# A change to a kernel

A Trainium2 kernel in Tile. Each change is traced through the code before it is run; then its result is given, and at the end why.

## The inputs

From the reference program:

~~~python
D_MODEL = 1024
BATCH = 1
SEQ = 4096
DEPTH = 1
DEC_BATCH = 1
DEC_SEQ = 32
PAST_LEN = 4096
CHUNK = 64
WINDOW = 128
D_MIX = D_MODEL
ATTN_WIDTH = D_MIX // 2
GLA_WIDTH = D_MIX - ATTN_WIDTH
HEAD_DIM = 64
N_HEADS = ATTN_WIDTH // HEAD_DIM
N_KV_HEADS = 2
GQA_GROUP = N_HEADS // N_KV_HEADS
ROT_DIM = HEAD_DIM // 4
ROPE_THETA = 500000.0
GLA_HEADS = 4
GLA_DV = GLA_WIDTH // GLA_HEADS
GLA_DK = GLA_DV // 2
GLA_RANK = 16
GATE_TAU = 16.0
NORM_EPS = 1e-6
IN_SIZES = (N_HEADS * HEAD_DIM, N_KV_HEADS * HEAD_DIM, N_KV_HEADS * HEAD_DIM, ATTN_WIDTH,
            GLA_HEADS * GLA_DK, GLA_HEADS * GLA_DK, GLA_WIDTH, GLA_WIDTH, GLA_RANK)
D_IN = sum(IN_SIZES)
kernel_name = 'hymba_swa_sink_gla_streaming_step'
_drawn_inputs = setup_inputs
def setup_inputs(seed: int = 0) -> dict:
    key = jax.random.key(seed)
    ks = jax.random.split(key, 13)
    nrm = jax.random.normal
    f32 = jnp.float32
    return {
        'x_prompt': nrm(ks[0], (BATCH, SEQ, D_MODEL), f32),
        'x_sample': nrm(ks[1], (DEC_BATCH, DEC_SEQ, D_MODEL), f32),
        'cache_k': nrm(ks[2], (DEPTH, DEC_BATCH, WINDOW, N_KV_HEADS, HEAD_DIM), f32),
        'cache_v': nrm(ks[3], (DEPTH, DEC_BATCH, WINDOW, N_KV_HEADS, HEAD_DIM), f32),
        'state_gla': 0.5 * nrm(ks[4], (DEPTH, DEC_BATCH, GLA_HEADS, GLA_DK, GLA_DV), f32),
        'norm_pre_w': 1.0 + 0.01 * nrm(ks[5], (DEPTH, D_MODEL), f32),
        'w_in': nrm(ks[6], (DEPTH, D_MODEL, D_IN), f32) * (D_MODEL ** -0.5),
        'attn_sinks': 0.5 * nrm(ks[7], (DEPTH, N_HEADS), f32),
        'w_gk_up': nrm(ks[8], (DEPTH, GLA_RANK, GLA_HEADS * GLA_DK), f32) * (GLA_RANK ** -0.5),
        'b_gk': 0.1 * nrm(ks[9], (DEPTH, GLA_HEADS * GLA_DK), f32),
        'gla_norm_w': 1.0 + 0.01 * nrm(ks[10], (DEPTH, GLA_DV), f32),
        'w_out': nrm(ks[11], (DEPTH, D_MIX, D_MODEL), f32) * (D_MIX ** -0.5),
        'norm_post_w': 1.0 + 0.01 * nrm(ks[12], (DEPTH, D_MODEL), f32),
    }
def setup_inputs(seed=0):
    import zlib
    import numpy as np
    out = dict(_drawn_inputs(seed))
    spreads = {}
    factors = {'norm_pre_w': 3.659,
     'attn_sinks': 64.0,
     'gla_norm_w': 38.265,
     'norm_post_w': 46.317,
     'cache_k': 8.0,
     'cache_v': 8.0,
     'state_gla': 3.75}
    for name, (base, spread) in spreads.items():
        noise = np.random.default_rng([zlib.crc32(name.encode()), seed]).standard_normal(out[name].shape)
        drawn = base * np.exp(spread * noise) if base else spread * noise
        out[name] = __import__('jax').numpy.asarray(drawn.astype(out[name].dtype))
    for name, factor in factors.items():
        out[name] = (out[name] * factor).astype(out[name].dtype)
    return out
~~~

## The kernel

This version passes the check below. Parts that the changes do not touch are left out, as marked.

~~~python
from contextlib import ExitStack
import concourse.bass as bass
import concourse.tile as tile
from concourse import mybir
from concourse.masks import make_identity
from concourse._compat import with_exitstack
F32 = mybir.dt.float32
BF16 = mybir.dt.bfloat16
U8 = mybir.dt.uint8
F32R = mybir.dt.float32r
I32 = mybir.dt.int32
AF = mybir.ActivationFunctionType
ALU = mybir.AluOpType
AX = mybir.AxisListType
PSUM = bass.MemoryType.PSUM
DRAM = bass.MemoryType.DRAM
P = 128
D = 1024
KC = D // P
SEQ = 4096
# ... lines 21 to 27 stand in the diff
@with_exitstack
def hybrid_kernel(
    ctx: ExitStack,
    tc: tile.TileContext,
    x: bass.AP,
    xT: bass.AP,
    w_in: bass.AP,
    w_out: bass.AP,
    npre: bass.AP,
    npost: bass.AP,
    gnw: bass.AP,
    bgk: bass.AP,
    wup: bass.AP,
    sinks: bass.AP,
    ckT: bass.AP,
    cv: bass.AP,
    state: bass.AP,
# ... lines 45 to 51 stand in the diff
    nsp: bass.AP,
    nks: bass.AP,
    nvs: bass.AP,
    nss: bass.AP,
):
    nc = tc.nc
    T = SEQ + NS
    NBLK = SEQ // TB
    LAST = NBLK - 1
    SB = NBLK // 2
    XB = TB + NS
    wp = ctx.enter_context(tc.tile_pool(name="wp", bufs=1))
    cp = ctx.enter_context(tc.tile_pool(name="cp", bufs=1))
    xp = ctx.enter_context(tc.tile_pool(name="xp", bufs=6))
    sp = ctx.enter_context(tc.tile_pool(name="sp", bufs=3))
    wk = ctx.enter_context(tc.tile_pool(name="wk", bufs=1))
    dp = ctx.enter_context(tc.tile_pool(name="dp", bufs=1, space=DRAM))
    pm = ctx.enter_context(tc.tile_pool(name="pm", bufs=4, space=PSUM))
    pc = ctx.enter_context(tc.tile_pool(name="pc", bufs=4, space=PSUM))
    mixg_d = dp.tile([512, T], F32, name="mixg_d")
    mixa_d = dp.tile([512, T], F32, name="mixa_d")
    rs_d = dp.tile([T, 1], F32, name="rs_d")
    BUFS = {"A": (2048, 6), "B": (2048, 6), "C": (2048, 6), "D": (2048, 6), "E": (4096, 3), "F": (1024, 10)}
    def tl(tag, shape, name, dt=F32):
        n = 2 if dt == BF16 else 4
        for d_ in shape[1:]:
            n *= d_
        assert n <= BUFS[tag][0], (name, n)
        return wk.tile(shape, dt, name=name, tag=tag, bufs=BUFS[tag][1])
    def mm_bank(name):
        return pm.tile([P, 512], F32, name=name, tag="mm")
    def ch_bank(name):
        return pc.tile([P, 512], F32, name=name, tag="ch")
    nc.scalar.preload_act_table_set("natural_log_exp_and_others")
    npre_sb = cp.tile([P, KC], F32, name="npre_sb")
    nc.sync.dma_start(npre_sb, npre)
    def rsqrt_mean(out, ssum, n, width, tag):
        rows, n_ = ssum.shape
        w_ = sp.tile([P, 4, width], F32, name=f"w_{tag}", tag=f"rw{width}", bufs=2)
        v, l, r0, q = [w_[:rows, j, :n_] for j in range(4)]
        nc.vector.tensor_scalar(v, ssum, 1.0 / n, EPS, op0=ALU.mult, op1=ALU.add)
        nc.scalar.activation(l, v, AF.Ln)
        nc.scalar.activation(r0, l, AF.Exp, scale=-0.5)
        nc.vector.tensor_tensor(q, r0, r0, op=ALU.mult)
        nc.vector.tensor_tensor(q, q, v, op=ALU.mult)
        nc.vector.tensor_scalar(q, q, -0.5, 1.5, op0=ALU.mult, op1=ALU.add)
        nc.vector.tensor_tensor(out, r0, q, op=ALU.mult)
    def split(hi, lo, src, eng=None):
        nc.scalar.activation(hi, src, AF.Copy)
        (eng or nc.vector).tensor_tensor(lo, src, hi.bitcast(F32), op=ALU.subtract)
    def split_w(hi, lo, st, scale):
        nc.scalar.activation(hi, st, AF.Copy, scale=scale)
        nc.vector.scalar_tensor_tensor(lo, st, scale, hi.bitcast(F32), op0=ALU.mult, op1=ALU.subtract)
    def stage():
        return xp.tile([P, 2 * XB], F32, name="xst", tag="xst", bufs=3)
    def wa_tiles(pre):
        return [[wp.tile([P, 512], F32R, name=f"{pre}a{k}{s}", tag=f"wa{k}{s}") for s in "hl"] for k in range(KC)]
    def wb_tiles(pre):
        return [[wp.tile([P, 768], F32R, name=f"{pre}b{k}{s}", tag=f"wb{k}{s}") for s in "hl"] for k in range(KC)]
    def load_x(blk, pre, srcs):
        nt = XB if (blk == SB and pre != "o") else TB
        t0 = blk * TB
        hs, ls = [], []
        for h in range(KC // 2):
            st = stage()[:, : 2 * nt].rearrange("p (c t) -> p c t", t=nt)
            src = srcs[h // 2][h % 2 * 2 * P : (h % 2 * 2 + 2) * P].rearrange("(c p) t -> p c t", p=P)
            nc.sync.dma_start(st[:, :, :TB], src[:, :, t0 : t0 + TB])
            if nt == XB:
                nc.sync.dma_start(st[:, :, TB:], src[:, :, SEQ:T])
            hi = xp.tile([P, 2, XB], F32R, name=f"{pre}xh", tag="xh")
            lo = xp.tile([P, 2, XB], F32R, name=f"{pre}xl", tag="xl")
            split(hi[:, :, :nt], lo[:, :, :nt], st, nc.gpsimd)
# ... lines 124 to 126 left out
    def stack_tile(pre):
        t_ = tl("E", [P, KC, P], f"{pre}stk", F32R)
        nc.gpsimd.memset(t_.bitcast(F32), 0.0)
        return t_
    def stack_sample(pre, hs, ls):
        t_ = stack_tile(pre)
        for k in range(KC):
            nc.gpsimd.tensor_copy(t_[:, k, 0:NS], hs[k][:, TB:XB].bitcast(F32))
            nc.gpsimd.tensor_copy(t_[:, k, NS : 2 * NS], ls[k][:, TB:XB].bitcast(F32))
        return t_
    def load_stack(pre, srcs):
        t_ = stack_tile(pre)
        for h in range(2):
            st = stage()[:, : 4 * NS].rearrange("p (c t) -> p c t", t=NS)
            nc.sync.dma_start(st, srcs[h][:, SEQ:T].rearrange("(c p) t -> p c t", p=P))
# ... lines 142 to 151 left out
    def proj_N(pss, w_of, passes_of):
        for k in range(KC):
            passes = passes_of(k)
            cols = 0
            for i, (a, hl) in enumerate(passes):
                for g, ps in enumerate(pss):
                    nc.tensor.matmul(ps, a, w_of(k, hl, g), start=(k == 0 and i == 0),
                                     stop=(k == KC - 1 and i == len(passes) - 1))
                    cols += ps.shape[1]
            yield cols / 2.4
    def tile_passes(hs, ls, t):
        ts_ = slice(t * P, t * P + P)
        return lambda k: ((hs[k][:, ts_], 0), (hs[k][:, ts_], 1), (ls[k][:, ts_], 0))
    def stack_passes(stk):
        return lambda k: ((stk[:, k], 0), (stk[:, k], 1))
    def unstack(outs):
        zs = []
        for o_ in outs:
            wd = o_.shape[1]
# ... lines 171 to 178 left out
    G = {}
    def gla_consts():
        ident = cp.tile([P, P], F32, name="ident")
# ... lines 182 to 204 left out
        for t_ in gts + bd + sbd:
            nc.gpsimd.memset(t_.bitcast(F32), 0.0)
        for t_ in ats:
# ... lines 208 to 212 left out
        G.update(ident=ident, gnw=gnw_sb, bgk=bgk_sb, msk=msk, rst=rst, wu=wu, gts=gts, ats=ats, bd=bd, sbd=sbd, p=Sp, s=Ss, nb=0, nt=0)
# ... lines 214 to 219 left out
        G.update(wa=wa)
    def gla_weights_b():
        wb = wb_tiles("g")
        wc = [wp.tile([P, KC, 272], F32R, name=f"gc{s}", tag=f"wc{s}") for s in "hl"]
# ... lines 224 to 233 left out
        G.update(wb=wb, wc=wc)
    def load_gla(blk):
# ... lines 236 to 238 left out
        for key, t0, n in [("p", blk * TB, TB)] + ([("s", SEQ, NS)] if blk == SB else []):
            ntl, pt = max(1, n // P), min(n, P)
# ... lines 241 to 249 left out
            R = xp.tile([P, min(n, TB)], F32, name="R" + key, tag="R" + key, bufs=1)
# ... lines 251 to 255 left out
    def gla_proj(blk, loaded):
        hs, ls, rss = loaded
        last = blk == SB
        wa, wb, wc = G["wa"], G["wb"], G["wc"]
        keys = [("p", blk * TB, TB)] + ([("s", SEQ, NS)] if last else [])
        cs = []
        for (key, t0, n), (rs, R) in zip(keys, rss):
# ... lines 263 to 273 left out
        for j, nm in ((0, "q"), (1, "k")):
            sc = 0.125 if j == 0 else 1.0
            ps = None
            for c2 in range(2):
                cc = (2 * j + c2) * P
                w_of = lambda k: (wa[k][0][:, cc : cc + P], wa[k][1][:, cc : cc + P])
                if last:
                    ps = mm_bank("psb")
# ... lines 282 to 285 left out
                        nc.vector.scalar_tensor_tensor(qk_tile(c, nm)[:, c2, :n], ps[:, off : off + n], sc, c["R"][:, :n], op0=ALU.mult, op1=ALU.mult)
                        off += n
                else:
                    ps = mm_bank("psb") if ps is None else ps
# ... lines 290 to 298 left out
    def gla_proj_s(blk, loaded):
# ... lines 300 to 302 left out
    def gla_proj_n(c, passes_of):
        wb, wc = G["wb"], G["wc"]
        if True:
            pt = min(c["n"], P)
            c["gl"] = []
            for i in range(max(1, c["n"] // P)):
                pss = [mm_bank("psn") for _ in range(3)]
# ... lines 310 to 333 left out
    def gla_chain(c):
        key, t0, n, qf, kf = c["key"], c["t0"], c["n"], c["q"], c["k"]
        ident, bgk_sb = G["ident"], G["bgk"]
        ntl, pt = max(1, n // P), min(n, P)
# ... lines 338 to 355 left out
        nc.scalar.activation(ta, ta, AF.Exp, scale=-1.0)
        nc.scalar.activation(ta, ta, AF.Ln, bias=1.0)
# ... lines 358 to 370 left out
        nc.scalar.activation(tb, ta, AF.Exp, scale=1.0 / 16)
        nc.scalar.activation(ta, ta, AF.Exp, scale=-1.0 / 16)
        nc.scalar.activation(fm, cm, AF.Exp, scale=1.0 / 16)
# ... lines 374 to 385 left out
        def scores(i):
            tw = slice(i * P, i * P + P)
            at = G["ats"][G["nt"] % 2]
            G["nt"] += 1
            for d_, s_ in zip(bd, (qh, ql)):
                for e_ in range(2):
                    r_ = slice(64 * e_, 64 * e_ + 64)
# ... lines 393 to 401 left out
            kn = tl("F", [P, 256], "kn")
# ... lines 403 to 406 left out
        def outputs(i, at, kn):
            tw = slice(i * P, i * P + P)
# ... lines 409 to 411 left out
            for e_ in range(2):
                r_ = slice(64 * e_, 64 * e_ + 64)
                split(sbd[0][r_, :, e_, :], sbd[1][r_, :, e_, :], Sm[r_])
            pu = ch_bank("pu")[:, :256].rearrange("p (a e) -> p a e", a=2)
            for h in range(4):
                p_, b_ = h // 2, 64 * (h % 2)
                nc.tensor.matmul(pu[b_ : b_ + 64, p_, :], kn[:, h * 64 : (h + 1) * 64], vf[:, h * P : (h + 1) * P], start=True, stop=True)
            Sn = tl("F", [P, 2, P], "Sn")
            nc.vector.tensor_tensor(Sn, pu, Sm, op=ALU.add)
            nc.vector.tensor_tensor(Sn, Sn, el[:, :, i].unsqueeze(2).to_broadcast([P, 2, P]), op=ALU.mult)
            G[key] = Sn
            po = ch_bank("po")
            for p_ in range(2):
                for e_ in range(2):
                    h = 2 * p_ + e_
                    nc.tensor.matmul(po[:, h * P : (h + 1) * P], at[:, h, :], vf[:, h * P : (h + 1) * P], start=(e_ == 0), stop=False)
                for n_, (a_, b_) in enumerate(((qh, sbd[0]), (qh, sbd[1]), (ql, sbd[0]))):
                    nc.tensor.matmul(po[:, 256 * p_ : 256 * p_ + 256], a_[:, p_, tw], b_[:, p_], start=False, stop=(n_ == 2))
            og = tl("A", [P, 512], "og")[:pt]
            nc.scalar.activation(og, po[:pt], AF.Square)
            s4 = sp.tile([P, 4], F32, name="s4", tag="s4", bufs=2)[:pt]
            nc.vector.tensor_reduce(s4, og.rearrange("p (h e) -> p h e", h=4), axis=AX.X, op=ALU.add)
            rh = sp.tile([P, 4], F32, name="rh", tag="rh", bufs=2)[:pt]
            rsqrt_mean(rh, s4, P, 4, "h")
            for h in range(4):
                hs_ = slice(h * P, (h + 1) * P)
                nc.vector.scalar_tensor_tensor(og[:, hs_], po[:pt, hs_], rh[:, h : h + 1], sg[:, hs_], op0=ALU.mult, op1=ALU.mult)
            return og
        mx = tl("E", [P, 4, TB], "mxg")
        def mixT(i, og):
            px = ch_bank("px").rearrange("p (h t) -> p h t", t=P)
            for h in range(4):
                nc.tensor.transpose(px[:, h, :pt], og[:, h * P : (h + 1) * P], ident[:pt, :pt])
            nc.scalar.copy(mx[:, :, i * P : i * P + pt], px[:, :, :pt])
        yield 13000
        a0 = scores(0)
        yield 2500
        if ntl == 2:
            a1 = scores(1)
            yield 1300
        o0 = outputs(0, *a0)
        yield 2600
        if ntl == 2:
            o1 = outputs(1, *a1)
        yield 2600
        mixT(0, o0)
        yield 2600
        if ntl == 2:
            mixT(1, o1)
        nc.sync.dma_start(mixg_d[:, t0 : t0 + n].rearrange("(c p) t -> p c t", p=P), mx[:, :, :n])
        if key == "s":
            nc.sync.dma_start(nss, G["s"])
        elif c["blk"] == LAST:
            nc.sync.dma_start(nsp, G["p"])
    A = {}
    shuf = [(i + 8) % 16 if i < 16 else i for i in range(32)]
    def attn_weights_a():
        wa = wa_tiles("a")
        for k in range(KC):
            st = stage()[:, :512]
            nc.sync.dma_start(st, w_in[k * P : (k + 1) * P, 768:1280])
            split_w(wa[k][0], wa[k][1], st, npre_sb[:, k : k + 1])
        A.update(wa=wa)
    def attn_weights_b():
        wb = wb_tiles("a")
        for k in range(KC):
            for a_, b_ in ((512, 768), (0, 512)):
# ... lines 479 to 493 stand in the diff
            h0 = kb[64 * g : 64 * g + 64, g, 0, off : off + n]
            oth = 64 - 64 * g
            nc.scalar.activation(h0, src, AF.Copy)
# ... lines 497 to 507 stand in the diff
        hs, ls = loaded
        last = blk == SB
        t0 = blk * TB
        wa, wb = A["wa"], A["wb"]
        cs = [dict(key="p", t0=t0, n=TB, off=0, blk=blk, q=[])]
        if last:
            cs.append(dict(key="s", t0=SEQ, n=NS, off=TB, blk=blk, q=[]))
        for c in cs:
            n = c["n"]
            smp = c["key"] == "s"
            small = lambda nm, w_: sp.tile([P, w_], F32, name=nm, tag="s" + nm, bufs=1) if smp else tl("F", [P, TB], nm)
            c["R"], c["RC"], c["RS"] = [small(nm, NS)[:, :n] for nm in ("Ra", "RC", "RS")]
            row_scale(c["t0"], n, c["R"])
            nc.sync.dma_start(c["RC"], cosT[:, c["t0"] : c["t0"] + n])
            nc.sync.dma_start(c["RS"], sinT[:, c["t0"] : c["t0"] + n])
            nc.gpsimd.tensor_tensor(c["RC"], c["RC"], c["R"], op=ALU.mult)
            nc.gpsimd.tensor_tensor(c["RS"], c["RS"], c["R"], op=ALU.mult)
            c["sg"] = small("sg", 4 * NS).rearrange("p (c t) -> p c t", t=NS) if smp else tl("E", [P, 4, TB], "sgT")
        def rot(src, c):
            m, n = src.shape[1], c["n"]
            if n < P:
                raw, sw = [sp.tile([P, 1, NS], F32, name=nm + "s", tag=nm + "s", bufs=2) for nm in ("raw", "sw")]
            else:
                raw, sw = [tl("C", [P, 2, TB], nm)[:, :m, :n] for nm in ("raw", "sw")]
            nc.scalar.copy(raw, src)
            nc.vector.stream_shuffle(sw, raw, shuf)
            nc.gpsimd.tensor_tensor(sw, sw, c["RS"].unsqueeze(1).to_broadcast([P, m, n]), op=ALU.mult)
            nc.vector.tensor_tensor(raw, raw, c["RC"].unsqueeze(1).to_broadcast([P, m, n]), op=ALU.mult)
            nc.vector.tensor_tensor(raw, raw, sw, op=ALU.add)
            return raw
        def use_k(src, c):
            n = c["n"]
            kr = rot(src, c)[:, 0]
            c["kr"] = kr
            kb = wp.tile([P, 2, 2, P + TB], F32R, name="kb", tag="wch" if blk % 2 == (0 if c["key"] == "p" else 1) else "wcl")
            if c["key"] == "s":
# ... lines 544 to 575 stand in the diff
                m, n = src.shape[1], c["n"]
                jj = j
                xa = c["sg"][:, jj : jj + m, :n]
                nc.vector.tensor_tensor(xa, src, c["R"].unsqueeze(1).to_broadcast([P, m, n]), op=ALU.mult)
                e = sp.tile([P, 1, NS], F32, name="eas", tag="raws", bufs=2) if n < P else tl("C", [P, 2, TB], "ea")[:, :m, :n]
                nc.scalar.activation(e, xa, AF.Exp, scale=-1.0)
                nc.scalar.activation(e, e, AF.Ln, bias=1.0)
                nc.scalar.activation(e, e, AF.Exp, scale=-1.0)
                nc.gpsimd.tensor_tensor(xa, xa, e, op=ALU.mult)
            return use
        kvs = [(wb, 512, use_k), (wb, 640, use_v)]
        qs = [(wb, j * P, use_q) for j in range(4)]
        gs = [(wa, j * P, use_g(j)) for j in range(4)]
        pairs = [gs[:2], gs[2:], kvs, qs[:2], qs[2:]] if blk == 0 else [kvs, gs[:2], gs[2:], qs[:2], qs[2:]]
        for pair in pairs:
            if last:
                for w, cc, use in pair:
                    ps = mm_bank("psa")
                    yield from proj_T(ps[:, :XB], lambda k: (w[k][0][:, cc : cc + P], w[k][1][:, cc : cc + P]), hs, ls, XB)
                    for c in cs:
                        use(ps[:, c["off"] : c["off"] + c["n"]].unsqueeze(1), c)
            else:
                ps = mm_bank("psa").rearrange("p (c t) -> p c t", t=TB)
                for j, (w, cc, use) in enumerate(pair):
                    yield from proj_T(ps[:, j], lambda k: (w[k][0][:, cc : cc + P], w[k][1][:, cc : cc + P]), hs, ls, TB)
                if pair is kvs:
                    use_k(ps[:, 0:1], cs[0])
                    use_v(ps[:, 1:2], cs[0])
                else:
                    pair[0][2](ps, cs[0])
# ... lines 606 to 703 stand in the diff
        def store():
            nc.sync.dma_start(mixa_d[:, t0 : t0 + n].rearrange("(c p) t -> p c t", p=P), sgT[:, :, :n])
        units = [(i, g) for i in range(ntl) for g in range(2)]
        return [(scores, transp, values, i, g, store if (i, g) == units[-1] else None, vtransp if g == 0 else None) for i, g in units]
    pipe = []
    def attn_chain(c):
        U = 26400 / 22.5
        first = True
        for unit in (attn_units(c) if c is not None else [None, None]):
            if first and c is not None:
                yield 2 * U
            if unit is not None and unit[6] is not None:
                unit[6](unit[3])
            if unit is not None:
                pipe.append([unit, unit[0](unit[3], unit[4])])
            yield (1 if first and c is not None else 2) * U
            first = False
            if len(pipe) > (2 if unit is not None else 0) and len(pipe[0]) == 3:
                (_, _, val, i, g, store, _), _, pts = pipe.pop(0)
                val(i, g, pts)
                if store is not None:
                    store()
            yield U
            if len(pipe) > (1 if unit is not None else 0) and len(pipe[0 if unit is None else -2]) == 2:
                q = pipe[0 if unit is None else -2]
                q.append(q[0][1](q[0][3], q[0][4], q[1]))
            yield 2 * U
    O = {}
    def out_weights(half):
        if half == 0:
            ones_c = cp.tile([P, 1], F32, name="ones_c")
            nc.vector.memset(ones_c, 1.0)
            O.update(ones=ones_c, w=[None, None])
        O["w"][half] = (wa_tiles, wb_tiles)[half]("o")
        if True:
            for k in range(KC):
                st = stage()[:, :512]
                nc.sync.dma_start(st, w_out[k * P : (k + 1) * P, 512 * half : 512 * half + 512])
                d_ = O["w"][half][k]
                split_w(d_[0][:, :512], d_[1][:, :512], st, G["gnw"] if k >= 4 else O["ones"])
        if half == 1:
            npw = wp.tile([P, D], F32, name="npw", tag="wch")
            nc.sync.dma_start(npw, npost.to_broadcast([P, D]))
            O.update(npw=npw)
    def load_out(blk):
        if blk == NBLK:
            return load_stack("o", (mixa_d, mixg_d))
        return load_x(blk, "o", (mixa_d, mixg_d))
    def out_proj(blk, loaded):
        w, npw = O["w"], O["npw"]
        early = {}
        if blk == 0:
            for i in range(2):
                early[i] = [mm_bank("pso") for _ in range(2)]
                yield from proj_N(early[i][:1], lambda k, hl, g_: w[0][k][hl][:, :512], tile_passes(loaded[0], loaded[1], i))
        smp = blk == NBLK
        pt = NS if smp else P
        for i in range(1 if smp else 2):
            r0 = blk * TB + i * P
            xn = tl("E", [P, D], "xo")[:pt]
            nc.sync.dma_start(xn, x[r0 : r0 + pt])
            pss = early[i] if early else [mm_bank("pso") for _ in range(2)]
            passes = stack_passes(loaded) if smp else tile_passes(loaded[0], loaded[1], i)
            for g in (1,) if early else (0, 1):
                yield from proj_N([pss[g]], lambda k, hl, g_: w[g][k][hl][:, :512], passes)
            if smp:
                pss = unstack(pss)
            s2 = sp.tile([P, 2], F32, name="s2", tag="s2", bufs=2)[:pt]
            yt = [tl("A", [P, 512], "yt")[:pt] for g in range(2)]
            for g in range(2):
                nc.scalar.activation(yt[g], pss[g][:pt], AF.Square, accum_out=s2[:, g : g + 1])
            sm = sp.tile([P, 1], F32, name="sm", tag="sm", bufs=2)[:pt]
            nc.vector.tensor_tensor(sm, s2[:, 0:1], s2[:, 1:2], op=ALU.add)
            rp = sp.tile([P, 1], F32, name="rp", tag="rp", bufs=2)[:pt]
            rsqrt_mean(rp, sm, D, 1, "p")
            for g in range(2):
                gs = slice(512 * g, 512 * g + 512)
                nc.vector.scalar_tensor_tensor(yt[g], pss[g][:pt], rp, npw[:pt, gs], op0=ALU.mult, op1=ALU.mult)
                nc.gpsimd.tensor_tensor(yt[g], yt[g], xn[:, gs], op=ALU.add)
                nc.sync.dma_start(y[r0 : r0 + pt, gs], yt[g])
        return []
    phases = []
    for b in range(NBLK):
        phases.append((load_gla, gla_proj, gla_chain, b))
        if b == SB:
            phases.append((None, gla_proj_s, gla_chain, None))
    for b in range(NBLK):
        phases.append((load_attn, attn_proj, attn_chain, b))
    for b in range(NBLK // 2):
        phases.append((load_out, out_proj, None, b))
    phases.append((load_out, out_proj, None, NBLK))
    for b in range(NBLK // 2, NBLK):
        phases.append((load_out, out_proj, None, b))
    def chains(before, fn, cs, flush):
        yield from before or ()
        for c in cs:
            yield from fn(c)
        if flush:
            yield from fn(None)
    with tc.manual_schedule(engines={mybir.EngineType.PE}):
        nxt = load_gla(0)
        gla_weights_a()
        gla_consts()
        gla_weights_b()
        chain = None
        for s_, (ld, pj, ch, b) in enumerate(phases):
            cur = nxt
            if (pj, b) == (gla_proj, LAST):
                attn_weights_a()
                attn_consts()
            if (pj, b) == (attn_proj, 0):
                attn_weights_b()
            if (pj, b) == (attn_proj, LAST):
                out_weights(0)
            if (pj, b) == (out_proj, 0):
                out_weights(1)
            if pj is not gla_proj_s:
                later = [p for p in phases[s_ + 1 :] if p[0] is not None]
                nxt = later[0][0](later[0][3]) if later else None
            box = []
            def filler():
                box.append((yield from pj(b, cur)))
            fl = filler()
            credit = 0.0
            while chain is not None and not box:
                want = next(chain, None)
                if want is None:
                    chain = None
                    break
                credit -= want
                while credit < 0 and not box:
                    credit += next(fl, 0.0)
            for _ in fl:
                pass
            if ch is not None:
                if chain is not None and pj is not gla_proj_s:
                    for _ in chain:
                        pass
                    chain = None
                chain = chains(chain, ch, box[0], (pj, b) == (attn_proj, LAST))
        for _ in chain or ():
            pass
def _consts(np):
    T = SEQ + NS
    e = (-np.arange(8, dtype=np.float32) * np.float32(2.0 / 16)).astype(np.float64)
    inv = (500000.0 ** e).astype(np.float32)
    ang = (np.arange(T).astype(np.float32)[:, None] * inv[None, :]).astype(np.float64)
    cos, sin = np.cos(ang).astype(np.float32), np.sin(ang).astype(np.float32)
    cosT = np.ones((P, T), np.float32)
    sinT = np.zeros((P, T), np.float32)
    for h in range(2):
        b = 64 * h
        cosT[b : b + 8] = cos.T
        cosT[b + 8 : b + 16] = cos.T
        sinT[b : b + 8] = -sin.T
# ... lines 859 to 877 stand in the diff
        "w_in": g["w_in"][0],
        "w_out": g["w_out"][0],
        "npre": g["norm_pre_w"][0].reshape(KC, P).T,
        "npost": g["norm_post_w"],
# ... lines 882 to 895 stand in the diff
        "y": (SEQ + NS, D),
        "nkp": (P, P),
        "nvp": (P, P),
        "nsp": (P, 2, P),
        "nks": (NS, P),
        "nvs": (NS, P),
        "nss": (P, 2, P),
    }
    nc = _bacc.Bacc("TRN2", target_bir_lowering=False, num_devices=1)
    args = [nc.dram_tensor(k, a.shape, mybir.dt.from_np(a.dtype), kind="ExternalInput").ap() for k, a in arrs.items()]
    args += [nc.dram_tensor("out_" + k, s, F32, kind="ExternalOutput").ap() for k, s in outs.items()]
# ... lines 907 to 909 left out
    o = {k: np.asarray(r["out_" + k]) for k in outs}
    st = lambda a: a.transpose(1, 0, 2).reshape(1, 1, 4, 64, P)
    return (
        o["y"][None, :SEQ],
        o["y"][None, SEQ:],
        o["nkp"].reshape(1, 1, P, 2, 64),
        o["nvp"].reshape(1, 1, P, 2, 64),
        st(o["nsp"]),
        o["nks"].reshape(1, 1, NS, 2, 64),
        o["nvs"].reshape(1, 1, NS, 2, 64),
        st(o["nss"]),
    )
~~~

## The check

Each version is built for the chip and then run in the instruction-level simulator with its race detector on. The run must end, and the outputs must be finite and agree with the reference within bounds. A version can fail by a data race, a semaphore race, a deadlock, NaN or inf, wrong values, a read of memory that it has not written, or a refusal by the build. The simulator fills memory that was never written with NaN and refuses most reads of bytes that still belong to an earlier tile. Tile gives a tile its slot at its first write; tiles of one tag take their slots in the order in which the code first writes them, while other ready work may be reordered; a deadlock over slots is found when the kernel is built. The race detector takes semaphore waits and drains, with what follows from them, as order. Queue order serves between TensorE's matmuls and transposes, except in the row-tile case below; on another engine it does not order a compute instruction's write after an earlier compute instruction's read, whatever the distance. It also counts as data races, when nothing orders them, two engines on one PSUM bank and 32-partition quadrant, reads included; two matmuls from different row tiles of one tiling mode into one bank and quadrant; and two Pool instructions in which different Q7 cores both read or both write the same 16 partitions, the cores being counted from each operand's start partition. A wait on an engine's compute instruction covers its earlier compute instructions. Most reads of SBUF or PSUM bytes last written under another tensor's name are refused, padding included.

## Change 1, to the kernel above

~~~diff
--- before.py
+++ after.py
@@ -21,7 +21,6 @@
 NS = 32
 TB = 256
 EPS = 1e-6
-NEG = -1e30
 NA = 1280
 NG = 1552
 NN = 1040
@@ -45,7 +44,6 @@
     cosT: bass.AP,
     sinT: bass.AP,
     causal: bass.AP,
-    wmask: bass.AP,
     y: bass.AP,
     nkp: bass.AP,
     nvp: bass.AP,
@@ -479,15 +477,12 @@
                 st = stage()[:, : b_ - a_]
                 nc.sync.dma_start(st, w_in[k * P : (k + 1) * P, a_:b_])
                 split_w(wb[k][0][:, a_:b_], wb[k][1][:, a_:b_], st, npre_sb[:, k : k + 1])
-        A.update(wb=wb, kb=None, v=None)
+        A.update(wb=wb, kb=None, v=(None, None))
     def attn_consts():
-        sk = cp.tile([P, 8], F32, name="sk")
-        nc.sync.dma_start(sk, sinks.to_broadcast([P, 8]))
-        sk8 = cp.tile([P, 8], F32, name="sk8")
-        nc.vector.tensor_scalar(sk8, sk, 8.0, None, op0=ALU.mult)
-        wm = cp.tile([P, 256], F32, name="wm")
-        nc.sync.dma_start(wm, wmask[0])
-        A.update(sk=sk, sk8=sk8, wm=wm)
+        sk = cp.tile([P, 4], F32, name="sk")
+        for e_ in range(2):
+            nc.sync.dma_start(sk[64 * e_ : 64 * e_ + 64], sinks[:, e_ * 4 : e_ * 4 + 4].to_broadcast([64, 4]))
+        A.update(sk=sk)
     def kv_split(kf, kb, off, n):
         for g in range(2):
             src = kf[64 * g : 64 * g + 64, :n]
@@ -497,11 +492,6 @@
             nc.scalar.activation(kb[oth : oth + 64, g, 0, off : off + n], src, AF.Copy)
             nc.vector.tensor_tensor(kb[64 * g : 64 * g + 64, g, 1, off : off + n], src, h0.bitcast(F32), op=ALU.subtract)
             nc.vector.tensor_tensor(kb[oth : oth + 64, g, 1, off : off + n], src, h0.bitcast(F32), op=ALU.subtract)
-    def v_split(vn, rows):
-        v2 = tl("F", [P, 2, 2, 64], "v2", F32R)
-        vv = vn.rearrange("p (g d) -> p g d", g=2)
-        split(v2[:rows, :, 0, :], v2[:rows, :, 1, :], vv)
-        return v2
     def load_attn(blk):
         return load_x(blk, "a", (xT[0:512], xT[512:1024]))
     def attn_proj(blk, loaded):
@@ -544,32 +534,35 @@
                 kc = tl("F", [P, P], "kc")
                 nc.sync.dma_start(kc, ckT)
                 kv_split(kc, kb, 0, P)
-            elif blk == 0:
-                nc.gpsimd.memset(kb[:, :, :, 0:P].bitcast(F32), 0.0)
-            else:
+            elif blk > 0:
                 nc.gpsimd.tensor_copy(kb[:, :, :, 0:P], A["kb"][:, :, :, TB : TB + P].bitcast(F32))
             if c["key"] == "p":
                 A["kb"] = kb
             kv_split(kr, kb, P, n)
             c["kb"] = kb
         def use_v(src, c):
-            c["vT"] = (sp.tile([P, NS], F32, name="vTs", tag="vTs", bufs=1) if c["key"] == "s" else tl("F", [P, TB], "vT"))[:, : c["n"]]
-            nc.vector.tensor_tensor(c["vT"], src[:, 0], c["R"], op=ALU.mult)
+            n = c["n"]
+            c["vT"] = sp.tile([P, 64], F32, name="vTs", tag="vTs", bufs=1) if n < P else tl("F", [P, TB], "vT")
+            if n < P:
+                nc.gpsimd.memset(c["vT"], 0.0)
+            nc.vector.tensor_tensor(c["vT"][:, :n], src[:, 0], c["R"], op=ALU.mult)
         def use_q(src, c):
             n = c["n"]
             qr = rot(src, c)
             for b in range(qr.shape[1]):
                 if n < P:
                     if not c["q"]:
-                        c["qall"] = tl("E", [P, 4, 2, P], "q2s", F32R)
+                        c["qall"] = tl("D", [P, 4, 1, 2, 64], "q2s", F32R)
                         nc.gpsimd.memset(c["qall"].bitcast(F32), 0.0)
                     q2 = c["qall"][:, len(c["q"])]
                 else:
-                    q2 = tl("D", [P, 2, TB], "q2", F32R)
+                    q2 = tl("D", [P, 4, 2, 64], "q2", F32R)
+                tw = min(n, 64)
                 for e_ in range(2):
                     r_, o_ = slice(64 * e_, 64 * e_ + 64), slice(64 - 64 * e_, 128 - 64 * e_)
-                    nc.scalar.activation(q2[r_, e_, :n], qr[r_, b], AF.Copy)
-                    nc.vector.tensor_tensor(q2[o_, e_, :n], qr[r_, b], q2[r_, e_, :n].bitcast(F32), op=ALU.subtract)
+                    qv = qr[r_, b].rearrange("p (s t) -> p s t", t=tw)
+                    nc.scalar.activation(q2[r_, :, e_, :tw], qv, AF.Copy)
+                    nc.vector.tensor_tensor(q2[o_, :, e_, :tw], qv, q2[r_, :, e_, :tw].bitcast(F32), op=ALU.subtract)
                 c["q"].append(q2)
         def use_g(j):
             def use(src, c):
@@ -606,98 +599,131 @@
         return cs
     def attn_units(c):
         key, t0, n, blk, kb, sgT = c["key"], c["t0"], c["n"], c["blk"], c["kb"], c["sg"]
-        ident, sk, sk8 = G["ident"], A["sk"], A["sk8"]
-        ntl, pt = max(1, n // P), min(n, P)
-        if key == "s":
+        ident, sk = G["ident"], A["sk"]
+        smp = key == "s"
+        ntl, nu, pt = max(1, n // P), min(2, (n + 63) // 64), min(n, P)
+        if smp:
             cvt = tl("F", [P, P], "cvt")
             nc.sync.dma_start(cvt, cv)
-            vs = [v_split(cvt, P)]
-        elif blk == 0:
-            v2 = tl("F", [P, 2, 2, 64], "v2", F32R)
-            nc.gpsimd.memset(v2.bitcast(F32), 0.0)
-            vs = [v2]
-            wm1 = tl("F", [P, 256], "wm1")
-            nc.sync.dma_start(wm1, wmask[1])
+            vp = tl("F", [P, 2, 2, 64], "v2", F32R)
+            vv = cvt.rearrange("p (g d) -> p g d", g=2)
+            split(vp[:, :, 0, :], vp[:, :, 1, :], vv)
+            vs = [(vp, None)]
         else:
             vs = [A["v"]]
         def vtransp(i):
-            pv = ch_bank("pvt")
-            nc.tensor.transpose(pv[:pt, :P], c["vT"][:, i * P : i * P + pt], ident)
-            fin = key == "s" or (blk == LAST and i == ntl - 1)
+            pv = ch_bank("pvt").rearrange("p (s c) -> p s c", c=P)
+            v2, vd = tl("F", [P, 2, 2, 64], "v2", F32R), tl("B", [P, 2, 2, 2, 64], "vd", F32R)
+            if not smp:
+                nc.tensor.transpose(pv[:, 0], c["vT"][:, i * P : i * P + P], ident)
+            for s_ in range(nu):
+                o_ = i * P + 64 * s_
+                for r_ in (0, 64):
+                    nc.tensor.transpose(pv[r_ : r_ + 64, 1 + s_], c["vT"][:, o_ : o_ + 64], ident)
+            fin = smp or (blk == LAST and i == ntl - 1)
             if fin:
-                nc.tensor.transpose(pv[:pt, P : 2 * P], c["kr"][:, i * P : i * P + pt], ident)
-            vn = tl("F", [P, 2 * P], "vn")[:pt]
-            wd = 2 * P if fin else P
-            nc.scalar.copy(vn[:, :wd], pv[:pt, :wd])
-            if fin:
-                nc.sync.dma_start(nvp if key == "p" else nvs, vn[:, :P])
-                nc.sync.dma_start(nkp if key == "p" else nks, vn[:, P:])
-            vs.append(v_split(vn[:, :P], pt))
-            if key == "p":
+                nc.tensor.transpose(pv[:pt, 3], c["kr"][:, i * P : i * P + pt], ident)
+                vn = tl("F", [P, 2 * P], "vn")[:pt]
+                nc.scalar.copy(vn[:, :P], pv[:pt, 1 if smp else 0])
+                nc.scalar.copy(vn[:, P:], pv[:pt, 3])
+                nc.sync.dma_start(nvs if smp else nvp, vn[:, :P])
+                nc.sync.dma_start(nks if smp else nkp, vn[:, P:])
+            pvg = pv.rearrange("p s (g d) -> p s g d", g=2)
+            if not smp:
+                split(v2[:, :, 0, :], v2[:, :, 1, :], pvg[:, 0])
+            split(vd[:, :nu, :, 0, :], vd[:, :nu, :, 1, :], pvg[:, 1 : 1 + nu])
+            vs.append((v2, vd))
+            if not smp:
                 A["v"] = vs[-1]
-        nk = P + pt
+        def parts(i, u):
+            o_ = i * P
+            if not smp and blk == 0 and i == 0:
+                return (o_ + P, 64, None, 0) if u == 0 else (o_ + P, P, 0, None)
+            if u == 0:
+                return (o_, P + min(pt, 64), 0, P)
+            return (o_ + 64, P + 64, 64, 0)
         def scores(i, g):
-            wm = wm1 if (blk == 0 and i == 0) else A["wm"]
-            mx = sp.tile([P, 4], F32, name="mx", tag="mx")[:pt]
-            ll = sp.tile([P, 4], F32, name="ll", tag="ll")[:pt]
+            mx = sp.tile([P, 2, 2], F32, name="mx", tag="mx")
+            ll = sp.tile([P, 2, 2], F32, name="ll", tag="ll")
             pps = []
-            for b in range(2):
-                ps = ch_bank("pss").rearrange("p (c k) -> p c k", c=2)
-                pp = tl("A", [P, 2, 256], "pp")
-                for e_ in range(2):
-                    a_ = c["q"][2 * g + b][:, e_, i * P : i * P + P]
-                    nc.tensor.matmul(ps[:, e_, :nk], a_, kb[:, g, 0, i * P : i * P + nk], start=True, stop=False)
-                    nc.tensor.matmul(ps[:, e_, :nk], a_, kb[:, g, 1, i * P : i * P + nk], start=False, stop=True)
-                for e_ in range(2):
-                    hl = 2 * b + e_
-                    nc.vector.tensor_tensor_reduce(pp[:pt, e_, :nk], ps[:pt, e_, :nk], wm[:pt, :nk], 1.0, sk8[:pt, 4 * g + hl : 4 * g + hl + 1],
-                                                   op0=ALU.add, op1=ALU.max, accum_out=mx[:, hl : hl + 1])
+            pss = []
+            for u in range(nu):
+                ps = ch_bank("pss")[:, :384].rearrange("p (b k) -> p b k", b=2)
+                k0, nk, _, _ = parts(i, u)
+                for b in range(2):
+                    a_ = c["q"][2 * g + b][:, 2 * i + u].rearrange("p e t -> p (e t)")
+                    for hl in range(2):
+                        nc.tensor.matmul(ps[:, b, :nk], a_, kb[:, g, hl, k0 : k0 + nk], start=(hl == 0), stop=(hl == 1))
+                nc.vector.tensor_reduce(mx[:, u], ps[:, :, :nk], axis=AX.X, op=ALU.max)
+                pss.append(ps)
+            skb = sk[:, 2 * g : 2 * g + 2].unsqueeze(1).to_broadcast([P, nu, 2])
+            nb = sp.tile([P, 2, 2], F32, name="nb", tag="nb")
+            nc.vector.scalar_tensor_tensor(nb[:, :nu], mx[:, :nu], 0.125, skb, op0=ALU.mult, op1=ALU.max)
+            es = sp.tile([P, 2, 2], F32, name="es", tag="es")
+            nc.vector.tensor_tensor(es[:, :nu], skb, nb[:, :nu], op=ALU.subtract)
+            nc.vector.tensor_scalar(nb[:, :nu], nb[:, :nu], -1.0, None, op0=ALU.mult)
+            nc.scalar.activation(es[:, :nu], es[:, :nu], AF.Exp)
+            for u in range(nu):
+                nk = parts(i, u)[1]
+                pp = tl("A", [P, 2, 192], "pp")
+                if nk % 64:
+                    nc.gpsimd.memset(pp, 0.0)
+                for b in range(2):
+                    nc.scalar.activation(pp[:, b, :nk], pss[u][:, b, :nk], AF.Exp, scale=0.125, bias=nb[:, u, b : b + 1], accum_out=ll[:, u, b : b + 1])
                 pps.append(pp)
-            gs = slice(4 * g, 4 * g + 4)
-            nb = sp.tile([P, 4], F32, name="nb", tag="nb")[:pt]
-            nc.vector.tensor_scalar(nb, mx, -0.125, None, op0=ALU.mult)
-            es = sp.tile([P, 4], F32, name="es", tag="es")[:pt]
-            nc.vector.tensor_tensor(es, nb, sk[:pt, gs], op=ALU.add)
-            for hl in range(4):
-                pv_ = pps[hl // 2][:pt, hl % 2, :nk]
-                nc.scalar.activation(pv_, pv_, AF.Exp, scale=0.125, bias=nb[:, hl : hl + 1], accum_out=ll[:, hl : hl + 1])
-            nc.scalar.activation(es, es, AF.Exp)
-            nc.vector.tensor_tensor(ll, ll, es, op=ALU.add)
-            nc.vector.reciprocal(ll, ll)
-            for hl in range(4):
-                pv_ = pps[hl // 2][:pt, hl % 2, :nk]
-                nc.vector.tensor_scalar(pv_, pv_, ll[:, hl : hl + 1], None, op0=ALU.mult)
+            nc.vector.tensor_tensor(ll[:, :nu], ll[:, :nu], es[:, :nu], op=ALU.add)
+            nc.vector.reciprocal(ll[:, :nu], ll[:, :nu])
+            for u in range(nu):
+                nk = parts(i, u)[1]
+                for b in range(2):
+                    nc.vector.tensor_scalar(pps[u][:, b, :nk], pps[u][:, b, :nk], ll[:, u, b : b + 1], None, op0=ALU.mult)
             return pps
         def transp(i, g, pps):
-            out = []
-            for kbk in range(2):
-                kn = P if kbk == 0 else pt
-                px = ch_bank("ppT").rearrange("p (h t) -> p h t", t=P)
-                for hl in range(4):
-                    nc.tensor.transpose(px[:kn, hl, :pt], pps[hl // 2][:pt, hl % 2, kbk * P : kbk * P + kn], ident[:pt, :pt])
-                ph = tl("B", [P, 4, P], "ph", F32R)[:kn, :, :pt]
-                pl = tl("B", [P, 4, P], "pl", F32R)[:kn, :, :pt]
-                split(ph, pl, px[:kn, :, :pt])
-                out.append((ph, pl, kn))
-            return out
+            pf = mm_bank("ppF").rearrange("p (u t) -> p u t", u=2)
+            px = mm_bank("ppC").rearrange("p (u t) -> p u t", u=2)
+            fu, cu = [], []
+            for u in range(nu):
+                _, _, fo, co = parts(i, u)
+                for b in range(2):
+                    if fo is not None:
+                        nc.tensor.transpose(pf[:, u, b * P : b * P + P], pps[u][:, b, fo : fo + P], ident)
+                    if co is not None:
+                        nc.tensor.transpose(px[:64, u, b * P : b * P + P], pps[u][:, b, co : co + 64], ident)
+                if fo is not None:
+                    fu.append(u)
+                if co is not None:
+                    cu.append(u)
+            ph = tl("B", [P, 2, 256], "ph", F32R)
+            pl = tl("B", [P, 2, 256], "pl", F32R)
+            pd = tl("B", [P, 2, 256], "pd", F32R)
+            f_, c_ = slice(fu[0], fu[-1] + 1), slice(cu[0], cu[-1] + 1)
+            split(ph[:, f_], pl[:, f_], pf[:, f_])
+            nc.scalar.activation(pd[:64, c_], px[:64, c_], AF.Copy)
+            nc.vector.tensor_tensor(pd[64:, c_], px[:64, c_], pd[:64, c_].bitcast(F32), op=ALU.subtract)
+            return ph, pl, pd
         oTs = {}
         def values(i, g, pts):
             if i not in oTs:
                 oTs[i] = tl("C", [P, 4, P], "oT")
             oT = oTs[i]
-            po = ch_bank("poT").rearrange("p (h t) -> p h t", t=P)
-            m = 0
-            for kbk, (ph, pl, kn) in enumerate(pts):
-                va = vs[i + kbk][:kn, g].rearrange("p a d -> p (a d)")
-                for mv in (ph, pl):
-                    nc.tensor.matmul(po[:, :, :pt], va, mv, start=(m == 0), stop=(m == 3))
-                    m += 1
-            ol = tl("C", [64, 4, P], "ol")[:, :, :pt]
-            nc.scalar.copy(ol, po[64:128, :, :pt])
+            ph, pl, pd = pts
+            po = mm_bank("poT").rearrange("p (u t) -> p u t", u=2)
+            for u in range(nu):
+                _, _, fo, co = parts(i, u)
+                ms = []
+                if fo is not None:
+                    va = vs[i + u][0][:, g].rearrange("p a d -> p (a d)")
+                    ms += [(va, ph), (va, pl)]
+                if co is not None:
+                    ms.append((vs[i + 1 - u][1][:, u, g].rearrange("p a d -> p (a d)"), pd))
+                for m, (va, mv) in enumerate(ms):
+                    nc.tensor.matmul(po[:, u], va, mv[:, u], start=(m == 0), stop=(m == len(ms) - 1))
+            ol = tl("C", [64, 2, 256], "ol")[:, :nu]
+            nc.scalar.copy(ol, po[64:128, :nu])
+            pov, olv = [t_.rearrange("p u (b e t) -> p u b e t", b=2, e=2) for t_ in (po[0:64, :nu], ol)]
             for e_ in range(2):
-                nc.vector.tensor_tensor(oT[64 * e_ : 64 * e_ + 64, 2 * g : 2 * g + 2, :pt],
-                                        po[0:64].rearrange("p (b e) t -> p b e t", e=2)[:, :, e_, :pt],
-                                        ol.rearrange("p (b e) t -> p b e t", e=2)[:, :, e_], op=ALU.add)
+                ov = oT[64 * e_ : 64 * e_ + 64, 2 * g : 2 * g + 2, : 64 * nu].rearrange("p b (u t) -> p u b t", u=nu)
+                nc.vector.tensor_tensor(ov, pov[:, :, :, e_], olv[:, :, :, e_], op=ALU.add)
             if g == 1:
                 ts_ = slice(i * P, i * P + pt)
                 nc.gpsimd.tensor_tensor(sgT[:, :, ts_], sgT[:, :, ts_], oT[:, :, :pt], op=ALU.mult)
@@ -859,19 +885,14 @@
         sinT[b + 8 : b + 16] = sin.T
     j, i = np.arange(P)[:, None], np.arange(P)[None, :]
     causal = (j <= i).astype(np.int32)
-    wmask = np.zeros((3, P, 256), np.float32)
-    wmask[0, :64, 192:] = NEG
-    wmask[0, 64:, :64] = NEG
-    wmask[1] = wmask[0]
-    wmask[1, :, :128] = NEG
-    return cosT, sinT, causal, wmask
+    return cosT, sinT, causal
 def kernel(**inputs):
     import numpy as np
     import concourse.bacc as _bacc
     from concourse.bass_utils import run_bass_kernel_spmd as _run
     g = {k: np.asarray(v) for k, v in inputs.items()}
     x = np.concatenate([g["x_prompt"][0], g["x_sample"][0]], axis=0)
-    cosT, sinT, causal, wmask = _consts(np)
+    cosT, sinT, causal = _consts(np)
     arrs = {
         "x": x,
         "xT": x.T,
@@ -882,14 +903,13 @@
         "gnw": g["gla_norm_w"][0].reshape(P, 1),
         "bgk": g["b_gk"][0].reshape(2, P).T,
         "wup": g["w_gk_up"][0],
-        "sinks": g["attn_sinks"],
+        "sinks": g["attn_sinks"][0].reshape(4, 2).T.reshape(1, 8),
         "ckT": g["cache_k"][0, 0].reshape(P, P).T,
         "cv": g["cache_v"][0, 0].reshape(P, P),
         "state": g["state_gla"][0, 0].reshape(2, P, P).transpose(1, 0, 2),
         "cosT": cosT,
         "sinT": sinT,
         "causal": causal,
-        "wmask": wmask,
     }
     arrs = {"in_" + k: np.ascontiguousarray(v) for k, v in arrs.items()}
     outs = {
~~~

### Trace

1. The hunks in order.
   - `NEG` and `wmask` go: constant, argument, host array.
   - `A["v"]` becomes a pair. `sk` shrinks to [P,4], loaded by two DMAs; `sk8` and `wm` go. `v_split` goes.
   - `use_k`: the memset of `kb[..0:P]` in block 0 goes.
   - `use_v`: sample `vT` is [P,64], zeroed by Pool.
   - `use_q`: `q2` is [P,4,2,64] in tag D; `q2s` moves from E to D.
   - `vtransp`: one "ch" bank in four 128-column parts, `v2` in F, `vd` in B.
   - `scores`: rows become (e,t); one "ch" bank per u; `mx`, `ll`, `nb`, `es` are [P,2,2]; `pp` is [P,2,192] in A.
   - `transp`: two banks taken from "mm" (`ppF`, `ppC`) instead of "ch"; `ph`, `pl`, `pd` in B.
   - `values`: `poT` also from "mm"; `ol` in C.
   - Host: sinks permuted.

2. Sizes. `q2` is 4·2·64·4 = 2048 bytes, the D limit; `q2s` the same. `vd` 2·2·2·64·4 = 2048 and `ph` 2·256·4 = 2048, the B limit. `pp` 1536 in A, `v2` 1024 in F. Each meets the `tl` assert, and tag space does not grow.

3. Sinks. The host array is `reshape(4, 2).T`, so entry e·4+j is head 2j+e. `sk` rows 64e..64e+63 take columns e·4..e·4+3, and `scores` reads columns 2g..2g+1 with b. Score rows are (e t), from `"p e t -> p (e t)"`. Head 2(2g+b)+e matches.

4. Windows. For i, u=0 keys start at i·128 and cover 192: the whole previous tile (fo=0, `vs[i][0]`) and 64 of the current (co=128, `vs[i+1][1][:,0]`). For u=1 keys start at i·128+64: half of the previous tile (co=0, `vs[i][1][:,1]`), then the current one (fo=64, `vs[i+1][0]`). In block 0, i=0, u=0 has only co and u=1 only fo; columns 0..127 of `kb` are not read there, since `k0` is P, so the removed memset leaves no unwritten read. `fu`=[1], `cu`=[0], and `values` reads only those halves of `ph`, `pl`, `pd`.

5. Sample. nk = 160, so `nk % 64` is 32 and `pp` is zeroed before `pps[:, b, 128:192]` is transposed. `q2s` is zeroed, so rows t=32..63 are finite. `vT` columns 32..63 are zero. `v2` is never written there and `vs[1][0]` is never read, because nu=1 reads `vs[0][0]` and `vs[1][1]`. No NaN source.

6. Legality. `pd[64:] = px[:64] - pd[:64]` has one PSUM and one SBUF input starting in the same quadrant; the Trainium skill's PSUM page permits one PSUM tensor input for VectorE. The final add takes `po[0:64]` from PSUM and `ol` from SBUF. Transposes to `pv[64:128]` all have K=128, so they share one row tile. `ps` spans 384 columns of one bank; b=0 has stopped before b=1's `start` clears the bits. That clear leaves data alone.

7. Tag B, 6 slots. At `vtransp(i)` live tiles are `vd` of i-2 and i-1 plus three tiles of the transposed unit, and the new `vd` makes 6. `values` then frees three before `transp` writes three. `values` comes earlier on the PE, so this closes.

8. Tag "mm", 4 slots, now shared by the chain and the projections. During `attn_proj` one `psa` is filling while `transp` needs two, which is three. A preceding `psa` awaiting evacuation needs only work on ACT, DVE and Pool and DMA loads. Does `out_proj(0)` fit?

   It writes `early[0][0]` and `early[1][0]` first, then `early[0][1]` in `for g in (1,) if early`. `early[0][0]` cannot be released until `scalar_tensor_tensor(yt[g], pss[g][:pt], rp, ...)`, and `rp` needs the sum of both banks, thus all eight k of `early[0][1]`. Before the change these four banks filled "mm" exactly and the chain used only "ch".

9. The interleaving. In phase (out_proj, 0) the chain is that of block LAST, started fresh, since the previous one had already ended; `pipe` still holds two units. U = 26400/22.5 = 1173.33. A filler step writes 3·512 columns = 1536, giving 640.
   - Unit 1: yield 2U, then vtransp and scores, yield U, values, yield U, transp at 4U = 4693. The filler has made 8 steps (5120): only `early[0][0]` is held. With `ppF` and `ppC` that is three.
   - Unit 1 ends at 6U. Unit 2: scores, yield 2U; values at 8U = 9387, 15 steps, two banks held plus `poT`. Fits.
   - yield U, so transp comes at 9U = 10560. Sixteen steps give 10240, which is short, so `while credit < 0` takes a 17th. Steps 1–8 fill `early[0][0]`, 9–16 `early[1][0]`; step 17 is k=0 of `early[0][1]`. Three banks are held, none releasable before further PE work.

10. Then `transp` for that unit (LAST, `fo` and `co` both set): the first PE instruction writes `pf`, taking the fourth slot; the second writes `px`, needing a fifth. `pf` is released only after `split(ph[:, f_], pl[:, f_], pf[:, f_])`, which needs all four `pf` transposes, three of them after that `px` transpose in code. Could the PE reorder them? `with tc.manual_schedule(engines={mybir.EngineType.PE})` is wrapped around all of this and keeps the PE to the written order. The remaining steps of `early[0][1]` are also later on the PE. No slot can come free: a cycle.

11. Would an earlier chain end avoid it? The chain has four units plus two flush units, about 31U, while the 17 filler steps are reached at 9U. The `box` is still empty, since `out_proj(0)` has 32 steps. The calculation contains no run-time timing, so the order is fixed at build.

    The 32 is corrected: early halves are 16 steps and the g=1 halves 16 more, so 32 stands, 20480 in all; `box` is empty at 10560.

12. Weighing: the attention arithmetic, sinks, masks by range, sample padding and operand rules close. The "mm" demand of five at the second `transp` of block LAST inside `out_proj(0)` follows from fixed numbers and in-order PE. The forecast is a slot deadlock found when the kernel is built, before any value is computed. The remaining doubt is how strictly the manual schedule binds the PE.

Verdict before the run: it deadlocks (chance of passing: 8 in 100).

### Result

The version deadlocked.

~~~text
DeadlockException: Deadlock detected!
Tile oxh_18381 (needed by I-18383, InstActivation from kernel.py::98) is waiting for a slot of tag 'xh' of pool 'xp' (bufs=6); all of that tag's slots are held by oxh_17707, oxh_17713, oxh_17719, oxh_17725, oxh_18369, oxh_18375.
Tile xst_18791 (needed by I-18792, InstDMACopy from kernel.py::116) is waiting for a slot of tag 'xst' (without tag= or offset=, a tile's tag is its name) of pool 'xp' (bufs=3); all of that tag's slots are held by xst_18379, xst_18385, xst_18785.
Tile ppC_18567 (needed by I-18569, InstMatmult from kernel.py::691) is waiting for a slot of tag 'mm' of pool 'pm' (bufs=4); all of that tag's slots are held by ppF_18566, pso_18391, pso_18392, pso_18490.
Tile xo_18821 (needed by I-18822, InstDMACopy from kernel.py::790) is waiting for a slot of tag 'E' of pool 'wk' (bufs=3); all of that tag's slots are held by sgT_17737, xo_18561, xo_18688.
If the tiles on a line above must be live at the same time, raise bufs= for their tag or give some of them another tag.
  line 927, in kernel: with tile.TileContext(nc) as tc:
~~~

## Trying a fix

Steps 8 to 10 found it: `ppC_18567` is the fifth claimant of tag `mm` (bufs=4), behind `ppF_18566` and `pso_18391`, `pso_18392`, `pso_18490`. The `oxh`, `xst` and `xo` lines are followers. `transp` must claim at most one `mm` bank, so `ppC` returns to `ch`; `poT` alone also fits.

~~~diff
--- before.py
+++ after.py
@@ -681,5 +681,5 @@
         def transp(i, g, pps):
             pf = mm_bank("ppF").rearrange("p (u t) -> p u t", u=2)
-            px = mm_bank("ppC").rearrange("p (u t) -> p u t", u=2)
+            px = ch_bank("ppC").rearrange("p (u t) -> p u t", u=2)
             fu, cu = [], []
             for u in range(nu):
~~~

Three early `pso` banks plus `ppF`, or plus `poT`, make four in `mm`, and either chain bank is evacuated without later PE work. Tag `ch` now carries `pvt`, two `pss` and `ppC`; their readers need only slots in A, B and F freed by earlier PE instructions. Tag A peaks at four `pp` and two `yt`, exactly six. What remains is that tight count and a value fault or race the deadlock hid. Chance of passing: 77 in 100.

The patched version was refused by the build.

~~~text
DOES NOT COMPILE: (Matmult: I-8956)Source Kernel "kernel:"File "kernel.py",line 622 [INTERNAL_ERROR] [NCC_IBIR151] PSUM partition on transpose matrix multiplication outputs must be 0, got partition 64 instead!
[cut]
~~~

### A second try, on top of the first

The run shows the slot deadlock gone: the tile build completed, and a second fault that it hid now shows. The message, cut after two stack lines, names line 622 and I-8956: a transpose whose PSUM output starts at partition 64, where the compiler demands 0. In `vtransp`, `for r_ in (0, 64)` writes `pv[r_ : r_ + 64, 1 + s_]` by `nc.tensor.transpose`, and its second turn starts at 64. The change added this to put each 64-key half of V on both partition halves for `vd`. The duplicate is needed, because `pd` stacks high and low parts there. A repair must produce it without transpose mode. A plain matmul of the same slice against `ident` gives the same values, and `pu[b_ : b_ + 64, p_, :]` already writes partition 64 that way. The other printed transposes start at partition 0.

~~~diff
--- before.py
+++ after.py
@@ -620,5 +620,5 @@
                 o_ = i * P + 64 * s_
                 for r_ in (0, 64):
-                    nc.tensor.transpose(pv[r_ : r_ + 64, 1 + s_], c["vT"][:, o_ : o_ + 64], ident)
+                    nc.tensor.matmul(pv[r_ : r_ + 64, 1 + s_], c["vT"][:, o_ : o_ + 64], ident, start=True, stop=True)
             fin = smp or (blk == LAST and i == ntl - 1)
             if fin:
~~~

The output is [64, 128], from a [128, 64] stationary slice and the [128, 128] identity, all F32, like the `pu` matmuls. Each product is complete in one matmul, and `start=True` clears bits but no neighbouring data. K stays 128, hence one row tile. Slots and order are unchanged. Rounding of an F32 matmul by ones and zeros should be negligible. Another compiler refusal, or a value error or race seen only when the simulator runs, remains possible. Chance of passing: 82 in 100.

The patched version passed the check.

The run confirms both patches together, though not on a chip; neither value path was isolated. They cure both faults: the bank demand falls and the refused output form is gone. `ppC` gives up its move to "mm"; the legal transpose at partition 0 also became a matmul. That the `pu` matmuls are all F32 rests on left-out lines, which make `vf`. Three statements are too strong. "`transp` must claim at most one `mm` bank": holding fewer early banks would serve too. "need only slots in A, B and F": the `pss` reduction also writes `mx` from `sp`. "must produce it without transpose mode": one transpose of duplicated columns could write from partition 0.

## Why change 1 failed

The deciding rule is that a bank is held until its last reader, and a reader that needs later PE work cannot free it for earlier PE work. Slots given at first write stand under The check; PE order comes from `manual_schedule`. Before the change the chain took only `ch_bank`, so "mm" held just four `pso`.

The second fault has its own rule, stated by the compiler's refusal of this F32 transpose: the PSUM output of an F32 transpose starts at partition 0. A plain F32 matmul is not bound by it, as the passing `pu` lines show. The old `vtransp` kept to the rule, with `pv[:pt, :P]`.

On a chip. The build stops while the instructions are being ordered, so no program exists and nothing reaches a chip.

The trace in hindsight. The deadlock forecast was right, and by the true cause. Steps 8 to 10 decided it. Recounted: a filler step is 3·512/2.4 = 640; 9U = 10560 needs 17 steps, the 17th being k=0 of `early[0][1]`. The ids agree: `xo_18561`, a DMA and three matmuls leave room for exactly that one step before `ppF_18566`, and I-18569, the blocked matmul, is the second after `ppC_18567`. 31U and 32 steps also recount. The result settles the doubt in step 12 about the manual schedule. Step 6 looked at the row tile of the transposes to `pv[64:128]` but not at their output's start partition, so the legality it closed was not complete; the compiler's refusal came only once the deadlock was gone. Step 12 repeats the fault where it says that the operand rules close. In step 10, "that unit" must be read as the block's first: in the second unit's turn `attn_chain` transposes `pipe[-2]`. `fo` and `co` are set for both, so the count stands. The attention arithmetic of steps 3 to 5 ran in the patched version and passed.

To carry over. When a change moves PSUM tiles to another pool tag, add up the banks of every generator that interleaves on an in-order PE, at each yield and in every phase, and count as held any bank whose release needs later PE work. Check the start partition of each transpose output as well: a build that stops early hides later refusals.
